# A change to a kernel

A Trainium2 kernel in raw Bass for eight cores. Each change is traced through the code before it is run; then its result is given, and at the end why.

## The inputs

From the reference program:

~~~python
D_MODEL = 2048
BATCH = 1
SEQ = 256
DEPTH = 1
DEC_BATCH = 8
DEC_SEQ = 4
PAST_LEN = 2048
PAGE_SIZE = 128
HEAD_DIM = 128
MLSTM_HEADS = 8
GDN_HEADS = 8
MLSTM_WIDTH = MLSTM_HEADS * HEAD_DIM
GDN_WIDTH = GDN_HEADS * HEAD_DIM
MIX_WIDTH = MLSTM_WIDTH + GDN_WIDTH
CONV_W = 4
N_META = 16
CHUNK = 64
D_FF = -(-8 * D_MODEL // (3 * 256)) * 256
EPS = 1e-6
IN_SIZES = (MLSTM_WIDTH,) * 4 + (MLSTM_HEADS,) * 2 + (GDN_WIDTH,) * 4 + (GDN_HEADS,) * 2
IN_COLS = sum(IN_SIZES)
kernel_name = "hymba_mlstm_gdn_decode_step"
_drawn_inputs = setup_inputs
def setup_inputs(seed: int = 0) -> dict:
    key = jax.random.key(seed)
    ks = jax.random.split(key, 32)
    f32 = jnp.float32
    nrm = lambda k, shape, s: jax.random.normal(k, shape, f32) * s
    gain = lambda k, shape: 1.0 + 0.05 * jax.random.normal(k, shape, f32)
    dt = jnp.exp(jax.random.uniform(ks[20], (DEPTH, GDN_HEADS), f32, np.log(1e-3), np.log(1e-1)))
    return {
        "x_prompt": nrm(ks[0], (BATCH, SEQ, D_MODEL), 1.0),
        "x_sample": nrm(ks[1], (DEC_BATCH, DEC_SEQ, D_MODEL), 1.0),
        "state_mlstm_C": nrm(ks[2], (DEPTH, DEC_BATCH, MLSTM_HEADS, HEAD_DIM, HEAD_DIM), 0.1),
        "state_mlstm_n": nrm(ks[3], (DEPTH, DEC_BATCH, MLSTM_HEADS, HEAD_DIM), 0.5),
        "state_mlstm_m": 2.0 + nrm(ks[4], (DEPTH, DEC_BATCH, MLSTM_HEADS), 1.0),
        "state_gdn_S": nrm(ks[5], (DEPTH, DEC_BATCH, GDN_HEADS, HEAD_DIM, HEAD_DIM), 0.05),
        "state_gdn_conv": nrm(ks[6], (DEPTH, DEC_BATCH, CONV_W - 1, 3 * GDN_WIDTH), 0.5),
        "meta_tokens": nrm(ks[7], (N_META, D_MODEL), 1.0),
        "norm_pre_mix": gain(ks[8], (DEPTH, D_MODEL)),
        "norm_post_mix": gain(ks[9], (DEPTH, D_MODEL)),
        "norm_pre_ffn": gain(ks[10], (DEPTH, D_MODEL)),
        "norm_post_ffn": gain(ks[11], (DEPTH, D_MODEL)),
        "w_in": nrm(ks[12], (DEPTH, D_MODEL, IN_COLS), D_MODEL ** -0.5),
        "mlstm_b_i": nrm(ks[13], (DEPTH, MLSTM_HEADS), 0.1),
        "mlstm_b_f": 3.0 + nrm(ks[14], (DEPTH, MLSTM_HEADS), 0.5),
        "mlstm_norm": gain(ks[15], (DEPTH, MLSTM_HEADS, HEAD_DIM)),
        "gdn_conv_w": nrm(ks[16], (DEPTH, CONV_W, 3 * GDN_WIDTH), CONV_W ** -0.5),
        "gdn_A_log": jnp.log(jax.random.uniform(ks[17], (DEPTH, GDN_HEADS), f32, 1.0, 16.0)),
        "gdn_dt_bias": jnp.log(jnp.expm1(dt)),
        "gdn_norm": gain(ks[18], (DEPTH, GDN_HEADS, HEAD_DIM)),
        "w_out": nrm(ks[19], (DEPTH, MIX_WIDTH, D_MODEL), MIX_WIDTH ** -0.5),
        "w_gate_up": nrm(ks[21], (DEPTH, D_MODEL, 2 * D_FF), D_MODEL ** -0.5),
        "w_down": nrm(ks[22], (DEPTH, D_FF, D_MODEL), D_FF ** -0.5),
    }
def setup_inputs(seed=0):
    import zlib
    import numpy as np
    out = dict(_drawn_inputs(seed))
    spreads = {}
    factors = {}
    for name, (base, spread) in spreads.items():
        noise = np.random.default_rng([zlib.crc32(name.encode()), seed]).standard_normal(out[name].shape)
        drawn = base * np.exp(spread * noise) if base else spread * noise
        out[name] = __import__('jax').numpy.asarray(drawn.astype(out[name].dtype))
    for name, factor in factors.items():
        out[name] = (out[name] * factor).astype(out[name].dtype)
    return out
~~~

## The kernel

This version passes the check below. Parts that the changes do not touch are left out, as marked.

~~~python
from contextlib import ExitStack
import numpy as np
import concourse.bass as bass
from concourse import mybir
F32 = mybir.dt.float32
F32R = mybir.dt.float32r
U8 = mybir.dt.uint8
ALU = mybir.AluOpType
ACT = mybir.ActivationFunctionType
CORES = 8
P = 128
D = 2048
KT = D // P
H = 8
# ... lines 15 to 18 left out
OWN = OWN_P + DEC
# ... lines 20 to 27 left out
LO = 64
# ... lines 29 to 55 left out
    return sum(n for _, _, n in extents(lv))
# ... lines 57 to 103 left out
class Steps:
    def __init__(self, sem, names):
        self.sem, self.names, self.done = sem, names.split(), 0
    def at(self, it, name):
        return it * len(self.names) + self.names.index(name) + 1
    def step(self, name):
        assert self.names[self.done % len(self.names)] == name, (name, self.names[self.done % len(self.names)])
        self.done += 1
        return self.sem, 1
def need(eng, *steps):
    for c, it, name in steps:
        if it >= 0:
            eng.wait_ge(c.sem, c.at(it, name))
U_OUT = 8 * H
U_FF = U_OUT + KT
# ... lines 119 to 122 left out
_at = FF_ORDER.index
# ... lines 124 to 127 left out
LAST_W = 2048 // LAST_PARTS
UNITS = U_FF + len(FF_ORDER)
OUT_ORDER = [x for h in range(H) for x in (h, H + h)]
T0, T3, GK, GV, MK, MV = 0, 3, 4, 5, 6, 7
DONE = [2, 4, 6, 8, 16, 24, 32, 40]
# ... lines 133 to 140 stand in the diff
    for u in range(UNITS):
        if u == U_OUT + early:
            turn = list(range(early, early + late)) + turn
            last += [U_OUT - 1] * late
        if u in extra:
# ... lines 146 to 153 left out
MIX_AT = U_FF + RAW_SLOTS + LATE_RAW
STATES_AT = (MIX_AT + 1, MIX_AT + 2)
RAW_PLACES = RAW_SLOTS + LATE_RAW + 1 + len(STATES_AT)
RAW_AT, RAW_BEFORE = places(RAW_SLOTS, LATE_RAW, (MIX_AT,) + STATES_AT)
RAW_USE = [RAW_AT[:u + 1].count(RAW_AT[u]) for u in range(UNITS)]
HI_AHEAD = HI_SLOTS
SPLIT = [u for u in range(UNITS) if is_split(u)]
HI_COUNT = {u: n + 1 for n, u in enumerate(SPLIT)}
# ... lines 162 to 167 stand in the diff
FIRST_ROUND = ["cols"] + ROUND
LAST_ROUND = [x + (x + 1) // 2 if isinstance(x, int) else x for x in ROUND]
ROUNDS = [FIRST_ROUND] + [ROUND] * (H - 2) + [LAST_ROUND]
def parts_before(order):
# ... lines 172 to 180 left out
def build_layer(nc, A, O):
    with ExitStack() as ctx:
        def sb(name, shape, dt=F32, c=ctx):
            return c.enter_context(nc.sbuf_tensor(name, shape, dt))
        def sem(name):
            return ctx.enter_context(nc.semaphore(name))
        raw_w = ExitStack()
        raw = [sb(f"raw{i}", [P, 2048], F32, raw_w) for i in range(RAW_SLOTS)]
# ... lines 189 to 195 left out
        raw += [sb(f"raw{RAW_SLOTS + i}", [P, 2048], F32, late_w) for i in range(LATE_RAW - 1)]
        late_w.close()
        wlo += [sb(f"wlo{RAW_SLOTS + i}", [P, 2048], F32R, late_w) for i in range(LATE_RAW - 1)]
        x_own = sb("x_own", [P, KT, OWN], F32, late_w)
        late_w.close()
        ctx.enter_context(nc.sbuf_tensor("u_room", [P, max(KT * TU, (LATE_RAW - 1) * 2048 + KT * OWN)], F32))
        early = ExitStack()
        u_own = sb("u_own", [P, KT, LO + HQ], F32R, early)
        head_sel = sb("head_sel", [H, H, P], F32, early)
        early.close()
        raw.append(sb(f"raw{len(raw)}", [P, 2048], F32, early))
        early.close()
        wlo.append(sb(f"wlo{len(wlo)}", [P, 2048], F32R, early))
        early.close()
        ctx.enter_context(nc.sbuf_tensor("early_room", [P, KT * (LO + HQ) + H * P], F32))
        wg = ExitStack()
# ... lines 212 to 217 stand in the diff
        eps_c = sb("eps_c", [P, 2])
        convw = sb("convw", [P, TAPS * 3 * H])
        conv_in = sb("conv_in", [P, 3, H, HALO])
        conv_out = sb("conv_out", [P, 3, H, 2 * HALO])
# ... lines 222 to 237 left out
        def C(name, rows=P):
            a, b = CONST_AT[name]
            return cst[0:rows, a:b]
        ident, ones, mean = C("ident"), C("ones"), C("mean")
# ... lines 242 to 248 left out
        sq = m_("sq", [P, T + OWN])
# ... lines 250 to 263 left out
        osq, g_mix, gates_zo, g_gate = l_("osq", [P, OWN]), l_("g_mix", [P, OWN]), l_("gates_zo", [P, 2, OWN]), l_("g_gate", [P, OWN])
# ... lines 265 to 267 left out
        hm, hsq, m_mix = l_("hm", [P, P]), l_("hsq", [P, P]), l_("m_mix", [P, OWN])
# ... lines 269 to 279 left out
        x_t = sb("x_t", [P, KT, TU], F32, x_ctx)
        x_ctx.close()
        f_ctx = ExitStack()
        f_ = lambda name, shape, dt=F32: sb(name, shape, dt, f_ctx)
        y_rows = f_("y_rows", [LO + OWN, D])
        u2 = f_("u2", [P, KT, LO + OWN], F32R)
# ... lines 286 to 292 stand in the diff
        extra_w.close()
        wlo.append(sb(f"wlo{len(wlo)}", [P, 2048], F32R, f_ctx))
        f_ctx.close()
        raw += raw_states
# ... lines 297 to 304 left out
        psum = ctx.enter_context(nc.psum_tensor("psum", [P, 8, 512], F32))
        raw_in = [sem(f"raw_in{i}") for i in range(RAW_PLACES)]
        last_in = [sem(f"last_in{i}") for i in range(LAST_PARTS)]
        hi_done, lo_done, unit_done = sem("hi_done"), sem("lo_done"), sem("unit_done")
        x_in = [sem(f"x_in{i}") for i in range(4)]
        norms_in, const_in, small_in, joins_in, gates_in, states_in, x_own_in = (sem(n) for n in (
            "norms_in", "const_in", "small_in", "joins_in", "gates_in", "states_in", "x_own_in"))
        stored, states_out, y_stored, ffn_pads = sem("stored"), sem("states_out"), sem("y_stored"), sem("ffn_pads")
        a_pool = Steps(sem("a_pool"), "eps upad sq0 sq1 once zst zcs pads")
        a_act = Steps(sem("a_act"), "sq2 sq3 uo ln r rc0 rc1 ea abs exp ln1 bexp iexp em eg end wl kh")
        a_dve = Steps(sem("a_dve"), "xn0 xn1 xn2 xn3 ulo gates z0 z1 z2 z3 li0 li1 yf0 yf1 yf2 an lf lb sp lfv lgv bsc gsc c t8 mx ng msc rown it wlp wls ngg kh0 kh1 kh2 kh3"
                      + " gb gown egi nb bc mo joins cols")
        a_pe = Steps(sem("a_pe"), "gates ss rc sel cols")
        ev = Steps(sem("ev"), "t tqq tqs tqz tqm")
        kv = Steps(sem("kv"), "gk gv mk mv")
        n_pe = Steps(sem("n_pe"), "tq")
        n_pool = Steps(sem("n_pool"), "padq pad save saveq samp sampq")
        n_conv = Steps(sem("n_conv"), " ".join(f"c{c}{i}" for c in "qkv" for i in range(TAPS)))
        n_dve = Steps(sem("n_dve"), "kp ks qp qs vp vs")
        n_act = Steps(sem("n_act"), "k1 k2 k3 esq v1 v2 v3")
        lvs = range(1, LEVELS)
        g_pe = Steps(sem("g_pe"), names_in(ROUND, False))
        g_act = Steps(sem("g_act"), "ln rs decx deco z1 z2 z3 vb0 vb1 vb2 osq oln ors mixhi")
        g_dve = Steps(sem("g_dve"), "bct e0 e1 e2 eo kn qn qeg nat qkd u0 t0 p1 t1 u1 kh0 kh1 p2 t2 u2 kh2 kh3 p3 t3 u3 p4 t4 u4 gate p5 t5 u5 p6 u6"
                      " w0 s1 x1 w1 s2 x2 w2 ss sp omul omix mixlo")
        g_pool = Steps(sem("g_pool"), "ui")
# ... lines 331 to 344 stand in the diff
            return lo_done, LO_COUNT[u]
        def parts_of(u):
            w = LAST_W if u == UNITS - 1 else 2048
            return [(a, a + w) for a in range(0, 2048, w)]
        def arrival(u, n):
            return (last_in[n], 16) if u == UNITS - 1 else (raw_in[RAW_AT[u]], 16 * RAW_USE[u])
        def split_hi(act, u):
            if HI_BEFORE[u] >= 0:
                act.wait_ge(unit_done, HI_BEFORE[u] + 1)
            for n, (a, b) in enumerate(parts_of(u)):
                act.wait_ge(*arrival(u, n))
                act.activation(whi[HI_AT[u]][:, a:b], raw[RAW_AT[u]][:, a:b], ACT.Copy).then_inc(hi_done, 1)
        def split_lo(eng, u):
            for n, (a, b) in enumerate(parts_of(u)):
                eng.wait_ge(hi_done, HI_COUNT[u] + n)
                eng.tensor_tensor(wlo[RAW_AT[u]][:, a:b], raw[RAW_AT[u]][:, a:b], whi[HI_AT[u]][:, a:b].bitcast(F32),
                                  ALU.subtract).then_inc(lo_done, 1)
        def split_half(dve, u, half):
            dve.wait_ge(hi_done, HI_COUNT[u])
            at = slice(1024 * half, 1024 * half + 1024)
            ins = dve.tensor_tensor(wlo[RAW_AT[u]][:, at], raw[RAW_AT[u]][:, at], whi[HI_AT[u]][:, at].bitcast(F32), ALU.subtract)
            if half:
                ins.then_inc(lo_done, 1)
# ... lines 368 to 380 left out
        by8 = lambda t: t[:, :, :].rearrange("p (b k) t -> p b k t", b=2)
        banks8 = lambda b: psum[:, b:b + 2, 0:8 * OWN].rearrange("p b (k t) -> p b k t", k=8)
        weights8 = lambda n: norms[:, n * KT:n * KT + KT].rearrange("p (b k) -> p b k", b=2).unsqueeze(3).to_broadcast([P, 2, 8, OWN])
        each_tile = lambda t: t[:, :].unsqueeze(1).to_broadcast([P, KT, OWN])
# ... lines 385 to 388 left out
        def _(sp):
            for q in range(4):
                sp.dma_start(x_t[:, 4 * q:4 * q + 4, :], A["x_t"][:, 4 * q:4 * q + 4, :]).then_inc(x_in[q], 16)
            sp.dma_start(wg_raw[:, :, :], A["w_gates"]).then_inc(gates_in, 16)
            for u in range(UNITS):
                if u == 5:
                    sp.dma_start(states[:, :, :], A["states"]).then_inc(states_in, 16)
                if u == MIX_AT:
                    sp.wait_ge(ffn_pads, 1)
                if u in STATES_AT:
                    sp.wait_ge(states_out, 16 * 2 * H)
                if RAW_BEFORE[u] >= 0:
                    sp.wait_ge(unit_done, RAW_BEFORE[u] + 1)
                if u < U_OUT:
                    src = A["w_in"][u]
                elif u < U_FF:
                    src = A["w_out"][OUT_ORDER[u - U_OUT]]
                else:
                    kind, g, i = FF_ORDER[u - U_FF]
                    src = A["w_gate_up"][8 * g + i] if kind == "gu" else A["w_down"][4 * g + i]
                for n, (a, b) in enumerate(parts_of(u)):
                    sp.dma_start(raw[RAW_AT[u]][:, a:b], src[:, a:b]).then_inc(arrival(u, n)[0], 16)
                if u == 1:
                    for dst, name in ((convw, "convw"), (conv_in, "conv_in"), (head_sel, "head_sel"), (row_c, "scan"),
                                      (valid, "valid"), (bias8, "bias8"), (mp, "m_in")):
                        src = A[name]
                        sp.dma_start(dst[tuple(slice(None) for _ in src.shape)], src).then_inc(small_in, 16)
                if RAW_BEFORE[u] == U_OUT - 1 > RAW_BEFORE[u - 1]:
# ... lines 417 to 426 stand in the diff
            pool.memset(r_own[:, :], 0.0)
            pool.memset(eps_c[:, 1:2], 1.0).then_inc(*a_pool.step("eps"))
            pool.memset(u_own[:, :, HQ:LO].bitcast(F32), 0.0).then_inc(*a_pool.step("upad"))
            for q in (0, 1):
                need(pool, (a_dve, 0, f"xn{q}"))
                pool.tensor_tensor(four(x_t, q), four(x_t, q), four(x_t, q), ALU.mult).then_inc(*a_pool.step(f"sq{q}"))
            need(pool, (a_pe, 0, "ss"))
            pool.memset(mix[:, :, OWN:LO].bitcast(F32), 0.0).then_inc(*a_pool.step("once"))
# ... lines 435 to 439 left out
            def cached_rows(h):
                need(pool, (n_conv, h - 1, "cv3"))
                pool.wait_ge(small_in, 16 * SMALL)
                pool.tensor_copy(stage_q[:, HALO + OWN_P:2 * HALO + OWN_P], conv_in[:, 0, h, :]).then_inc(*n_pool.step("padq"))
                pool.tensor_copy(stage[:, :, SAMPLE_AT - HALO:SAMPLE_AT], conv_in[:, 1:3, h, :]).then_inc(*n_pool.step("pad"))
            def last_rows(h):
                need(pool, (kv, h, "gv"))
                pool.tensor_copy(conv_out[:, 1:3, h, 0:HALO], stage[:, :, NP:NP + HALO]).then_inc(*n_pool.step("save"))
                pool.tensor_copy(conv_out[:, 0, h, 0:HALO], stage_q[:, OWN_P:OWN_P + HALO]).then_inc(*n_pool.step("saveq"))
                pool.tensor_copy(conv_out[:, 1:3, h, HALO:], stage[:, :, STAGE_W - HALO:STAGE_W]).then_inc(*n_pool.step("samp"))
                pool.tensor_copy(conv_out[:, 0, h, HALO:], stage_q[:, HQ:HQ + HALO]).then_inc(*n_pool.step("sampq"))
            def identities(h):
                need(pool, (g_pe, h - 1, "w2"))
                pool.tensor_tensor(uinv[:, 0:T], C("ident3"), C("ident3"), ALU.mult).then_inc(*g_pool.step("ui"))
            def store_states(h):
                need(pool, (g_dve, h, "sp"), (m_dve, h, "cn"))
                pool.dma_start(O["states"][:, h, :], states[:, h, :]).then_inc(states_out, 16)
                pool.dma_start(O["p_states"][:, h, :], p_states[:, h, :]).then_inc(states_out, 16)
# ... lines 458 to 464 left out
            pool.dma_start(O["m"], m_out[:, :]).then_inc(stored, 16)
# ... lines 466 to 476 left out
            pool.memset(h_st[:, :, :, OWN:LO].bitcast(F32), 0.0).then_inc(ffn_pads, 1)
            need(pool, (n_pool, H - 1, "sampq"))
            pool.dma_start(O["conv"], conv_out[:, :, :, :]).then_inc(stored, 16)
        @block.scalar
        def _(act):
            act.add_instruction(mybir.InstLoadActFuncSet(name=nc.get_next_instruction_name(), act_func_set_id=EXP_LN_SET,
                                                         engine=mybir.EngineType.Activation))
            act.dma_start(norms[:, :], A["norms"]).then_inc(norms_in, 16)
            act.dma_start(cst[:, :], A["table"]).then_inc(const_in, 16)
            def runner(own, it):
                def s(name, out, in_, fn, *needs, dep=True, **kw):
                    need(act, *needs)
                    if dep and own.done:
                        act.wait_ge(own.sem, own.done)
                    act.activation(out, in_, fn, **kw).then_inc(*own.step(name))
# ... lines 492 to 504 left out
            def own_rows(h):
                act.wait_ge(unit_done, 8 * h + T3 + 1)
# ... lines 507 to 540 left out
            split_hi(act, 8)
            split_hi(act, 9)
            swish(0, "k")
            squares_kq(0)
            split_hi(act, 10)
            swish(0, "v")
            split_hi(act, 11)
            def filling(h):
                hi = lambda g, i: (lambda: split_hi(act, 8 * g + i))
                todo = []
                if h + 1 < H:
                    todo += [(6, hi(h + 2, 0)), (9, hi(h + 2, 1)), (21, hi(h + 2, 2)), (27, hi(h + 2, 3)), (DONE[T3], lambda: own_rows(h + 1)),
# ... lines 553 to 559 stand in the diff
                        todo.pop(0)[1]()
                return go
            for h in range(H):
                go = filling(h)
                PARTS_BEFORE = parts_before(ROUNDS[h])
                g, m = runner(g_act, h), runner(m_act, h)
                b4, b5, b6, b7 = (psum[:, n, :] for n in range(4, 8))
                g("ln", sq[:, :], b4[:, 0:T + OWN], ACT.Ln, (g_pe, h, "ss"), bias=eps)
                g("rs", sq[:, :], sq[:, :], ACT.Exp, scale=-0.5)
# ... lines 569 to 572 left out
                need(act, (g_dve, h - 1, "omix"), (m_dve, h - 1, "mix"))
# ... lines 574 to 586 left out
                go(PARTS_BEFORE["x1"])
                m("hsq", hsq[0:OWN, :], hm[0:OWN, :], ACT.Square, (m_dve, h, "h"), dep=False, accum_out=h_sum[0:OWN, :])
                m("ln", h_sum[0:OWN, :], h_sum[0:OWN, :], ACT.Ln, scale=1.0 / P, bias=eps_c[0:OWN, 0:1])
# ... lines 590 to 596 left out
                g("mixhi", mix[:, H + h, 0:OWN], g_mix[:, :], ACT.Copy, (g_dve, h, "omix"), dep=False)
                m("mixhi", mix[:, h, 0:OWN], m_mix[:, :], ACT.Copy, (m_dve, h, "mix"), dep=False)
                go(99)
            def half(t, n):
                return t[:, 8 * n:8 * n + 8, :]
            def squares_of_rows(s, rows_at, at, pe_steps):
# ... lines 603 to 626 stand in the diff
                if kind == "gu" and j == 7:
                    act.wait_ge(unit_done, u + 1)
                    s("g", gu_rows[:, 0, :], psum[0:LO + OWN, 0, :], ACT.Copy, (f_pe, g - 1, "sel"), (o_act, 0, "r2"), dep=False,
                      scale=r_ffn[0:LO + OWN, :])
                if u + HI_AHEAD < UNITS:
                    split_hi(act, u + HI_AHEAD)
                if i in HIDDEN_AT:
# ... lines 634 to 636 left out
                    s("e", fe[:, :, :], gt, ACT.Exp, (f_pe, gg, "sel"), (f_dve, gg - 1, "a"), scale=-1.0)
                    s("l", fe[:, :, :], fe[:, :, :], ACT.Ln, bias=one)
                    s("s", fe[:, :, :], fe[:, :, :], ACT.Exp, scale=-1.0)
                    if gg >= 2:
                        act.wait_ge(unit_done, down_done(gg - 2))
                    s("hi", h_st[:, gg % 2, :, 0:OWN], fh[:, :, :], ACT.Copy, (f_dve, gg, "h"))
# ... lines 643 to 647 left out
        def _(pe):
            def mm(out, a, b, start=True, stop=True):
                return pe.matmul(out, a, b, start=start, stop=stop, skip_group_check=True)
            def all_tokens(out, w, k, start, stop):
                return pe.matmul(out, w, u_all[:, k, :], start=start, stop=stop)
            def own_tokens(bank, x, n, unit, at, start, stop):
                mm(psum[0:LO + n, bank, :], x[:, 0:LO + n], w_hi(unit, at, at + 512), start, False)
                return mm(psum[0:n, bank, :], x[:, 0:n], w_lo(unit, at, at + 512), False, stop)
            pe.wait_ge(const_in, 16)
            def squares(q):
# ... lines 658 to 669 left out
            squares(3).then_inc(*a_pe.step("ss"))
            def unit_part(h, part):
                i = next(i for i in range(8) if part < DONE[i])
                n, at = 8 * h + i, part - (DONE[i - 1] if i else 0)
                if i <= T3:
                    if at == 0:
                        pe.wait_ge(*lo_of(n))
# ... lines 677 to 681 left out
                    if at == 1:
                        ins.then_inc(unit_done, 1)
                    return
                bank = 0 if i in (GK, MK) else 1
                if at == 0:
                    pe.wait_ge(*arrival(n, 0))
                    need(pe, *{GK: [(kv, h - 1, "mk")], GV: [(kv, h - 1, "mv")], MK: [(kv, h, "gk")], MV: [(kv, h, "gv")]}[i])
                for k in (2 * at, 2 * at + 1):
                    ins = all_tokens(psum[:, bank, 0:TU], raw[RAW_AT[n]][:, k * P:k * P + P], k, k == 0, k == KT - 1)
                if at == 7:
                    ins.then_inc(unit_done, 1)
            def transpose_own(h):
                need(pe, (ev, h, "t"))
                for q in range(4):
                    ins = mm(psum[:, 2, q * HQ:q * HQ + HQ], q_rows[:, q * P:q * P + P], C("sel", LO + HQ))
                ins.then_inc(*n_pe.step("tq"))
# ... lines 698 to 709 stand in the diff
            for at in (0, LO):
                ins = mm(psum[at:at + HQ, 3, TU:TU + 1], r_all[0:1, TU - HQ:TU], ones[0:1, 0:1])
            ins.then_inc(*a_pe.step("rc"))
            need(pe, (a_dve, 0, "gates"), (a_act, 0, "rc1"))
            for q in range(4):
                ins = mm(psum[0:H, 3 + q, 0:TU], ident[0:4 * H, q * H:q * H + H], gates[:, :])
            ins.then_inc(*a_pe.step("sel"))
# ... lines 717 to 727 left out
            def round_steps(h):
# ... lines 729 to 733 left out
                def ss():
                    need(pe, (n_act, h, "esq"), (g_dve, h - 1, "omul"), (a_dve, 0, "cols"))
                    mm(b4[:, 0:T + OWN], ones, sq[:, :]).then_inc(*g_pe.step("ss"))
                def bc():
                    need(pe, (g_dve, h - 1, "w2"), (a_dve, 0, "egi"), (a_act, 0, "kh"))
                    pe.wait_ge(small_in, 16 * SMALL)
                    mm(b5[:, 0:B_W], head_sel[:, h, :], rows_b[:, :]).then_inc(*g_pe.step("bc"))
                def kk():
# ... lines 742 to 744 left out
                    mm(b4[0:OWN, T:T + OWN], kn[:, tokens(2)], qn[:, :]).then_inc(*g_pe.step("kk"))
# ... lines 746 to 783 left out
                def w0():
                    need(pe, (g_act, h, "vb2"), (g_dve, h, f"u{LEVELS - 1}"))
                    mm(b5[:, 0:P], uinv[:, 0:P], vb_tok[:, 0, :]).then_inc(*g_pe.step("w0"))
                def s1():
                    need(pe, (g_dve, h, "w0"))
                    mm(b6[:, 0:P], kh_tok[:, 0, :], wv[:, 0, :]).then_inc(*g_pe.step("s1"))
                def x1():
                    need(pe, (g_dve, h, "s1"))
                    mm(b4[:, 0:P], kn[:, P:2 * P], chunk[:, 0, :]).then_inc(*g_pe.step("x1"))
                def w1():
                    need(pe, (g_dve, h, "x1"))
                    mm(b5[:, P:2 * P], uinv[:, P:2 * P], vb_tok[:, 1, :]).then_inc(*g_pe.step("w1"))
                def s2():
                    need(pe, (g_dve, h, "w1"))
                    mm(b6[:, P:2 * P], kh_tok[:, 1, :], wv[:, 1, :]).then_inc(*g_pe.step("s2"))
                def x2():
# ... lines 800 to 802 left out
                    mm(b4[OWN_P:OWN, 0:P], kn[:, OWN0 + OWN_P:T], S_in).then_inc(*g_pe.step("x2"))
                def w2():
                    need(pe, (g_dve, h, "x2"))
                    mm(b5[0:OWN, 2 * P:3 * P], uinv[0:OWN, 2 * P:T], vb_tok[0:OWN, 2, :]).then_inc(*g_pe.step("w2"))
                def o():
                    need(pe, (g_dve, h, "w2"))
                    a = P + OWN
                    mm(b4[:, a:a + OWN], wv[0:OWN, 2, :], dec_own[0:OWN, :], True, False)
                    mm(b4[:, a:a + OWN_P], chunk[:, 1, :], qeg[:, 0:OWN_P], False, False)
                    mm(b4[:, a + OWN_P:a + OWN], S_in, qeg[:, OWN_P:OWN], False, True).then_inc(*g_pe.step("o"))
                def st():
                    mm(b6[:, 2 * P:3 * P], kh_tok[0:OWN, 2, :], wv[0:OWN, 2, :])
                    mm(b6[:, 3 * P:4 * P], kh_tok[0:OWN, 3, :], wv[0:OWN, 2, :]).then_inc(*g_pe.step("st"))
                def ms():
                    need(pe, (g_act, h, "osq"))
                    mm(b4[:, P + 2 * OWN:P + 3 * OWN], mean, osq[:, :]).then_inc(*g_pe.step("ms"))
# ... lines 819 to 833 left out
                def m_num():
# ... lines 835 to 838 left out
                    mm(b7[OWN_P:OWN, 0:CN], qi[:, :], states[:, h, 0:CN], False, True).then_inc(*m_pe.step("num"))
                def m_st():
# ... lines 841 to 843 left out
                    mm(b7[:, CN:2 * CN], kw[0:OWN, 3, :], v_tok[0:OWN, 2, :]).then_inc(*m_pe.step("st"))
# ... lines 845 to 847 left out
                steps = dict(cols=token_columns, ss=ss, bc=bc, kk=kk, trv=trv, trk=trk, w0=w0, s1=s1, x1=x1, w1=w1, s2=s2, x2=x2, w2=w2, o=o, st=st, ms=ms,
                             m_trk=m_trk, m_sc=m_sc, m_trv=m_trv, m_num=m_num, m_st=m_st, m_tro=m_tro)
                for lv in lvs:
                    steps[f"p{lv}"], steps[f"q{lv}"] = p(lv), q(lv)
                return steps
            for h in range(H):
                last = h == H - 1
                steps, part = round_steps(h), 0
                for x in ROUNDS[h]:
                    if not isinstance(x, int):
                        steps[x]()
                        continue
                    for part in range(part, min(part + x, 4 * (KT - 2) if last else DONE[MV])):
                        if last:
                            out_part(part // 4, part % 4)
                        else:
                            if part == TQ_AT:
# ... lines 865 to 886 stand in the diff
                    for j in range(4):
                        ins = mm(psum[:, 2 + half, j * OWN:j * OWN + OWN], gu_rows[:, half, j * P:j * P + P], C("sel", LO + OWN)[:, 0:OWN])
                ins.then_inc(*f_pe.step("sel"))
            for i, (kind, g, j) in enumerate(FF_ORDER):
# ... lines 891 to 896 stand in the diff
                        k = 2 * j + kk
                        for half in range(2):
                            ins = own_tokens(half, u2[:, k, :], OWN, u, 1024 * kk + 512 * half, k == 0, k == KT - 1)
                else:
                    if j == 0:
                        need(pe, (f_dve, g, "lo"))
                    for n in range(4):
                        if n and u == UNITS - 1:
                            ins.then_inc(unit_done, 1)
                            lo, count = lo_of(u)
# ... lines 907 to 920 stand in the diff
            def runner(own, it):
                def s(name, op, *args, dep=True, **kw):
                    if dep and own.done:
                        dve.wait_ge(own.sem, own.done)
                    op(*args, **kw).then_inc(*own.step(name))
# ... lines 926 to 929 left out
            for q in range(4):
                dve.wait_ge(x_in[q], 16)
                for k in range(4 * q, 4 * q + 4):
                    ins = ts(u_all[:, k, :], x_t[:, k, :], norms[:, k:k + 1], None, ALU.mult)
                ins.then_inc(*a_dve.step(f"xn{q}"))
            need(dve, (a_act, 0, "uo"))
            a("ulo", tt, u_own[:, :, LO:LO + HQ], u_all[:, :, TU - HQ:TU], u_own[:, :, 0:HQ].bitcast(F32), ALU.subtract)
# ... lines 937 to 986 left out
            def take(h, i):
                dve.wait_ge(unit_done, 8 * h + i + 1)
# ... lines 989 to 1037 left out
            split_lo(dve, 10)
            take(0, MK)
            silu(0, "v")
            split_lo(dve, 11)
            take(0, MV)
            def filling(h):
                lo = lambda g, i, half: (lambda: split_half(dve, 8 * g + i, half))
                conv = lambda g, c, taps: (lambda: convolve(g, c, taps))
                todo = []
                if h + 1 < H:
                    todo += [(8, lo(h + 2, 0, 0)), (10, lo(h + 2, 0, 1)), (11, lo(h + 2, 1, 0)), (13, lo(h + 2, 1, 1)),
                             (22, lo(h + 2, 2, 0)), (24, lo(h + 2, 2, 1)), (31, lo(h + 2, 3, 0)), (34, lo(h + 2, 3, 1)),
                             (14, conv(h + 1, "q", range(TAPS))), (17, lambda: take(h + 1, GK)), (18, conv(h + 1, "k", (0, 1))),
                             (19, conv(h + 1, "k", (2, 3))), (23, lambda: silu(h + 1, "k")), (25, lambda: take(h + 1, GV)),
# ... lines 1052 to 1059 stand in the diff
                        todo.pop(0)[1]()
                return go
            for h in range(H):
                go, before = filling(h), parts_before(ROUNDS[h])
                b4, b5, b6, b7 = (psum[:, n, :] for n in (4, 5, 6, 7))
                g, m = runner(g_dve, h), runner(m_dve, h)
                PT, UT = 0, T // 2
                col = lambda t, q, rows=P: cols[0:rows, t, q, h:h + 1]
                kept = lambda k, n=OWN: bct[:, k:k + n]
                cap_own = lambda t: C("cap_own")[:, t * OWN:t * OWN + OWN]
                group = lambda n: C("group", OWN)[:, n:n + 1]
                if h == 0:
                    need(dve, (a_pe, 0, "cols"))
                    a("cols", copy, cols[:, :, :, :].rearrange("p t q h -> p (t q h)"), psum[:, 7, 0:3 * GATE_COLS * H])
# ... lines 1074 to 1177 left out
                g("ss", stt, states[:, h, CN:CNS], states[:, h, CN:CNS], kept(K_EG + OWN - 1, 1), b6[:, 3 * P:4 * P], ALU.mult, ALU.add, dep=False)
                g("sp", stt, p_states[:, h, CN:CNS], chunk[:, 1, :], kept(K_EG + OWN_P - 1, 1), b6[:, 2 * P:3 * P], ALU.mult, ALU.add, dep=False)
                need(dve, (m_pe, h, "st"))
                m("cp", copy, p_states[:, h, 0:CN], b7[:, 0:CN], dep=False)
                m("cn", stt, states[:, h, 0:CN], states[:, h, 0:CN], kept(K_IN + DEC - 1, 1), b7[:, CN:2 * CN], ALU.mult, ALU.add, dep=False)
                go(before["ms"])
                need(dve, (g_act, h, "ors"))
                g("omul", stt, g_mix[:, :], b4[:, P + OWN:P + 2 * OWN], norms[:, 4 * KT + H + h:4 * KT + H + h + 1], osq[:, :], ALU.mult, ALU.mult, dep=False)
                g("omix", tt, g_mix[:, :], g_mix[:, :], g_gate[:, :], ALU.mult)
                need(dve, (m_pe, h, "tro"))
# ... lines 1188 to 1218 stand in the diff
                if kind == "gu" and j == 7:
                    dve.wait_ge(unit_done, u + 1)
                    need(dve, (f_pe, g - 1, "sel"))
                    need(dve, (o_act, 0, "r2"))
                    runner(f_dve, g)("u", ts, gu_rows[:, 1, :], psum[0:LO + OWN, 1, :], r_ffn[0:LO + OWN, :], None, ALU.mult, dep=False)
                if i in HIDDEN_AT:
# ... lines 1225 to 1228 left out
                    s("a", tt, fa[:, :, :], fe[:, :, :], by_j(2), ALU.mult)
                    s("h", tt, fh[:, :, :], fa[:, :, :], by_j(3), ALU.mult)
                    need(dve, (f_act, gg, "hi"))
                    s("lo", tt, h_st[:, gg % 2, :, LO:LO + OWN], fh[:, :, :], h_st[:, gg % 2, :, 0:OWN].bitcast(F32), ALU.subtract)
                if u + HI_AHEAD < UNITS:
                    split_lo(dve, u + HI_AHEAD)
            e = runner(e_dve, 0)
# ... lines 1236 to 1247 stand in the diff
def lay_out(inputs):
    g = lambda name: np.asarray(inputs[name])
    table, _, joins, scan, head_sel = constant_tables()
    w = g("w_in")[0]
# ... lines 1252 to 1278 left out
    for core in range(CORES):
# ... lines 1280 to 1291 left out
def put_together(results):
    y = [r["y_t"].transpose(1, 0, 2).reshape(D, OWN).T for r in results]
    C = lambda s: s[:, :, 0:P].transpose(1, 0, 2)
    n = lambda s: s[:, :, P].T
    S = lambda s: s[:, :, CN:].transpose(1, 0, 2)
# ... lines 1297 to 1304 left out
def kernel(**inputs):
# ... lines 1306 to 1310 left out
    O = {name: nc.dram_tensor(f"out_{name}", shape, F32, kind="ExternalOutput").ap() for name, shape in OUTPUTS.items()}
# ... lines 1312 to 1314 left out
~~~

## The check

Each version is built for the chip and then run in the instruction-level simulator with its race detector on. The run must end, and the outputs must be finite and agree with the reference within bounds. A version can fail by a data race, a semaphore race, a deadlock, NaN or inf, wrong values, a read of memory that it has not written, or a refusal by the build. The simulator fills memory that was never written with NaN and refuses most reads of bytes that still belong to an earlier tile.

## Change 1, to the kernel above

~~~diff
--- before.py
+++ after.py
@@ -133,8 +133,9 @@
 TQ_AT = 10
 RAW_SLOTS, HI_SLOTS = 8, 4
 LATE_RAW = 3
+PLAIN_OUT = (5, 8, 11, 13)
 def is_split(u):
-    return u >= U_OUT or u % 8 <= T3
+    return u % 8 <= T3 if u < U_OUT else u - U_OUT not in PLAIN_OUT
 def places(early, late, extra=()):
     where, before, last = [], [], [-1] * early
     turn = list(range(early))
@@ -162,6 +163,7 @@
 HI_AT = {u: n % HI_SLOTS for n, u in enumerate(SPLIT)}
 HI_BEFORE = {u: SPLIT[n - HI_SLOTS] if n >= HI_SLOTS else -1 for n, u in enumerate(SPLIT)}
 LO_COUNT = HI_COUNT
+OUT_TURN = {u - U_OUT: 4 * (HI_BEFORE[u] - U_OUT) + 4 for u in range(U_OUT, U_FF + 2) if is_split(u) and HI_BEFORE[u] >= U_OUT}
 ROUND = ["bc", "ss", 2, "kk", "trk", 2, "p1", 1, "q1", 2, "p2", 1, "q2", 3, "p3", 1, "q3", "trv", "m_trk", "m_sc", 2,
          "p4", 1, "q4", 3, "p5", 1, "q5", "m_trv", 2, "p6", 1, "q6", "m_num", 2,
          "w0", 1, "s1", 1, "x1", 2, "w1", 1, "s2", 1, "x2", 2, "w2", 1, "o", "st", "m_st", 2, "ms", "m_tro", 99]
@@ -212,6 +214,7 @@
         wg_raw = sb("wg_raw", [P, KT, 4 * H], F32, wg)
         wg.close()
         mix = sb("mix", [P, KT, LO + OWN], F32R)
+        mix_plain = sb("mix_plain", [P, len(PLAIN_OUT), OWN])
         cst = sb("cst", [P, CONST_W])
         joins = sb("joins", [P, 2 * LEVELS, T // 2], U8)
         norms = sb("norms", [P, 4 * KT + 2 * H])
@@ -286,7 +289,7 @@
         h_st = f_("h_st", [P, 2, 4, LO + OWN], F32R)
         gu_rows = f_("gu_rows", [LO + OWN, 2, 512])
         x1, zw, zsq = f_("x1", [P, KT, OWN]), f_("zw", [P, KT, OWN]), f_("zsq", [P, KT, OWN])
-        zr, sums, sums2 = f_("zr", [P, OWN]), f_("sums", [P, OWN]), f_("sums2", [P, LO + OWN])
+        zr, sums, sums2 = f_("zr", [P, OWN]), f_("sums", [P, 2, OWN]), f_("sums2", [P, LO + OWN])
         fe, fa, fh = f_("fe", [P, 4, OWN]), f_("fa", [P, 4, OWN]), f_("fh", [P, 4, OWN])
         extra_w = ExitStack()
         raw.append(sb(f"raw{len(raw)}", [P, 2048], F32, extra_w))
@@ -331,14 +334,15 @@
         m_pe = Steps(sem("m_pe"), names_in(ROUND, True))
         m_act = Steps(sem("m_act"), "exp v01 v2 absd hsq ln rs mixhi")
         m_dve = Steps(sem("m_dve"), "e0 e1 e2 kw0 kw1 kw2 kw3 pm qi dmax drec h hr cp cn mix mixlo")
-        o_act = Steps(sem("o_act"), "rows0 rows2 sq0 sq1 ln r uhi sqx ln2 r2")
-        o_dve = Steps(sem("o_dve"), "rows1 rows3 sum zw zr x1 uw ulo sum2 sum3")
+        o_act = Steps(sem("o_act"), "rows0 rows2 sq0 sq1 ln r uhia uhib sqx ln2 r2")
+        o_dve = Steps(sem("o_dve"), "rows1 rows3 suma zwa sumb zwb zra xa uwa zrb xb uloa uwb ulob sum2 sum3")
+        o_bank = Steps(sem("o_bank"), "b0 b1 b2")
         o_pe = Steps(sem("o_pe"), "sel0 sel1 sel2 sel3 ss ss2")
         f_act = Steps(sem("f_act"), "g e l s hi")
         f_dve = Steps(sem("f_dve"), "u a h lo")
         f_pe = Steps(sem("f_pe"), "sel")
         e_act = Steps(sem("e_act"), "rows0 rows2 sq0 sq1 ln r")
-        e_dve = Steps(sem("e_dve"), "rows1 rows3 sum zw zr y")
+        e_dve = Steps(sem("e_dve"), "rows1 rows3 suma zwa sumb zwb zra ya zrb yb")
         e_pe = Steps(sem("e_pe"), "sel0 sel1 sel2 sel3 ss")
         block = ctx.enter_context(nc.Block())
         def lo_of(u):
@@ -417,10 +421,11 @@
                     sp.dma_start(x_own[:, :, :], A["x_own"]).then_inc(x_own_in, 16)
                 if u == 4:
                     sp.dma_start(join_masks[:, :, :], A["joins"]).then_inc(joins_in, 16)
-            need(sp, (e_dve, 0, "y"))
-            sp.dma_start(O["y_t"], zw[:, :, :]).then_inc(y_stored, 16)
+            for n, name in enumerate("ab"):
+                need(sp, (e_dve, 0, "y" + name))
+                sp.dma_start(O["y_t"][:, 8 * n:8 * n + 8, :], zw[:, 8 * n:8 * n + 8, :]).then_inc(y_stored, 16)
             sp.wait_ge(stored, 16 * 2)
-            sp.wait_ge(y_stored, 16)
+            sp.wait_ge(y_stored, 16 * 2)
         @block.gpsimd
         def _(pool):
             pool.memset(eps_c[:, 0:1], EPS)
@@ -553,7 +558,7 @@
                              (TQ_AT + 1, lambda: own_columns(h + 1)), (20, lambda: swish(h + 1, "k")), (24, lambda: squares_kq(h + 1)),
                              (28, lambda: swish(h + 1, "v"))]
                 else:
-                    todo += [(4 * x - 12, lambda x=x: split_hi(act, U_OUT + x)) for x in range(HI_AHEAD, KT + 2)]
+                    todo += [(OUT_TURN[x], lambda x=x: split_hi(act, U_OUT + x)) for x in OUT_TURN]
                 todo.sort(key=lambda x: x[0])
                 def go(n):
                     while todo and todo[0][0] <= n:
@@ -603,24 +608,26 @@
                 for n in (0, 2):
                     if rows_at:
                         act.wait_ge(unit_done, UNITS + n)
+                    else:
+                        need(act, (o_bank, 0, f"b{n}"))
                     s(f"rows{n}", y_rows[:, 512 * n:512 * n + 512], psum[0:LO + OWN, rows_at + n, :], ACT.Copy, dep=False)
                 for n in range(2):
                     s(f"sq{n}", half(zsq, n), psum[:, at + n, 0:8 * OWN].rearrange("p (k t) -> p k t", k=8), ACT.Square,
                       (pe_steps, 0, f"sel{2 * n + 1}"), dep=False)
             o = runner(o_act, 0)
-            act.wait_ge(unit_done, U_FF)
             need(act, (n_pool, H - 1, "sampq"))
             squares_of_rows(o, 0, 4, o_pe)
             o("ln", zr[:, :], psum[:, 6, 0:OWN], ACT.Ln, (o_pe, 0, "ss"), scale=1.0 / KT, bias=eps)
             o("r", zr[:, :], zr[:, :], ACT.Exp, scale=-0.5)
-            o("uhi", u2[:, :, 0:OWN], zw[:, :, :], ACT.Copy, (o_dve, 0, "uw"))
+            for n, half_name in enumerate("ab"):
+                o("uhi" + half_name, half(u2, n)[:, :, 0:OWN], half(zw, n), ACT.Copy, (o_dve, 0, "uw" + half_name), dep=False)
             o("sqx", zsq[:, :, :], x1[:, :, :], ACT.Square, dep=False)
             for u in range(U_FF - 2, U_FF):
                 split_hi(act, u + HI_AHEAD)
             for i, (kind, g, j) in enumerate(FF_ORDER):
                 u = U_FF + i
                 s = runner(f_act, g)
-                if i == 2:
+                if i == 5:
                     rows = slice(0, LO + OWN)
                     o("ln2", r_ffn[rows, :], psum[rows, 6, 0:1], ACT.Ln, (o_pe, 0, "ss2"), scale=1.0 / KT, bias=eps_c[rows, 0:1])
                     o("r2", r_ffn[rows, :], r_ffn[rows, :], ACT.Exp, scale=-0.5)
@@ -698,12 +705,17 @@
             def out_part(x, bank):
                 u = U_OUT + x
                 if bank == 0:
-                    pe.wait_ge(*lo_of(u))
+                    pe.wait_ge(*(lo_of(u) if is_split(u) else arrival(u, 0)))
                 h = x // 2
                 need(pe, (g_dve, h, "mixlo"), (m_dve, h, "mixlo"), (kv, H - 1, "mv"), (ev, H - 1, "tqm"), (a_pool, 0, "once"))
-                ins = own_tokens(bank, mix[:, OUT_ORDER[x], :], OWN, u, 512 * bank, x == 0, x == KT - 1)
+                if is_split(u):
+                    ins = own_tokens(bank, mix[:, OUT_ORDER[x], :], OWN, u, 512 * bank, x == 0, x == KT - 1)
+                else:
+                    ins = mm(psum[0:OWN, bank, :], mix_plain[:, PLAIN_OUT.index(x), :], raw[RAW_AT[u]][:, 512 * bank:512 * bank + 512], False, False)
                 if bank == 3:
                     ins.then_inc(unit_done, 1)
+                elif x == KT - 1:
+                    ins.then_inc(*o_bank.step(f"b{bank}"))
             for part in range(DONE[T0]):
                 unit_part(0, part)
             need(pe, (a_act, 0, "r"))
@@ -865,22 +877,25 @@
                                 transpose_own(h + 1)
                             unit_part(h + 1, part)
                         part += 1
-            for x in (KT - 2, KT - 1):
-                for bank in range(4):
+            def to_channels(n, bank, counter, act_rows, dve_rows):
+                need(pe, (dve_rows if n % 2 else act_rows, 0, f"rows{n}"))
+                for k in range(4 * n, 4 * n + 4):
+                    ins = mm(psum[:, bank + k // 8, (k % 8) * OWN:(k % 8) * OWN + OWN], y_rows[:, k * P:k * P + P], C("sel", LO + OWN)[:, 0:OWN])
+                ins.then_inc(*counter.step(f"sel{n}"))
+            def mean_square(bank, counter, dve_steps):
+                for half in "ab":
+                    need(pe, (dve_steps, 0, "sum" + half))
+                    ins = mm(psum[:, bank, 0:OWN], mean, sums[:, "ab".index(half), :], half == "a", half == "b")
+                ins.then_inc(*counter.step("ss"))
+            for bank in range(4):
+                for x in (KT - 2, KT - 1):
                     out_part(x, bank)
-            def to_channels(bank, counter, act_rows, dve_rows):
-                for n in range(4):
-                    need(pe, (dve_rows if n % 2 else act_rows, 0, f"rows{n}"))
-                    for k in range(4 * n, 4 * n + 4):
-                        ins = mm(psum[:, bank + k // 8, (k % 8) * OWN:(k % 8) * OWN + OWN], y_rows[:, k * P:k * P + P], C("sel", LO + OWN)[:, 0:OWN])
-                    ins.then_inc(*counter.step(f"sel{n}"))
-            def mean_square(bank, counter, name):
-                mm(psum[:, bank, 0:OWN], mean, sums[:, :]).then_inc(*counter.step(name))
-            to_channels(4, o_pe, o_act, o_dve)
-            need(pe, (o_dve, 0, "sum"))
-            mean_square(6, o_pe, "ss")
+                if bank >= 2:
+                    to_channels(bank - 2, 4, o_pe, o_act, o_dve)
+            for n in (2, 3):
+                to_channels(n, 4, o_pe, o_act, o_dve)
+            mean_square(6, o_pe, o_dve)
             pe.wait_ge(ffn_pads, 1)
-            need(pe, (o_dve, 0, "ulo"))
             def hidden(g):
                 need(pe, (f_act, g, "g"), (f_dve, g, "u"), (f_dve, g - 1, "h"))
                 for half in range(2):
@@ -891,6 +906,8 @@
                 u = U_FF + i
                 pe.wait_ge(*lo_of(u))
                 if kind == "gu":
+                    if g == 0 and j in (0, 4):
+                        need(pe, (o_dve, 0, "uloa" if j == 0 else "ulob"))
                     if j == 0:
                         need(pe, (f_act, g - 1, "g"), (f_dve, g - 1, "u"))
                     for kk in range(2):
@@ -907,14 +924,14 @@
                             pe.wait_ge(lo, count + n)
                         ins = own_tokens(4 + n, h_st[:, g % 2, j, :], OWN, u, 512 * n, g == 0 and j == 0, g == FG - 1 and j == 3)
                 ins.then_inc(unit_done, 1)
-                if i == 1:
+                if i == 4:
                     need(pe, (o_dve, 0, "sum3"))
                     mm(psum[0:LO + OWN, 6, 0:1], sums2[:, :], mean[:, 0:1]).then_inc(*o_pe.step("ss2"))
                 if i in HIDDEN_AFTER:
                     hidden(HIDDEN_AFTER[i])
-            to_channels(0, e_pe, e_act, e_dve)
-            need(pe, (e_dve, 0, "sum"))
-            mean_square(2, e_pe, "ss")
+            for n in range(4):
+                to_channels(n, 0, e_pe, e_act, e_dve)
+            mean_square(2, e_pe, e_dve)
         @block.vector
         def _(dve):
             copy, tt, ts, stt = dve.tensor_copy, dve.tensor_tensor, dve.tensor_scalar, dve.scalar_tensor_tensor
@@ -1052,8 +1069,8 @@
                              (26, conv(h + 1, "v", (0, 1))), (27, conv(h + 1, "v", (2, 3))), (30, lambda: silu(h + 1, "v")),
                              (33, lambda: take(h + 1, MK)), (99, lambda: take(h + 1, MV))]
                 else:
-                    todo += [(4 * x - 11 + 2 * half, lambda x=x, half=half: split_half(dve, U_OUT + x, half))
-                             for x in range(HI_AHEAD, KT + 2) for half in range(2)]
+                    todo += [(OUT_TURN[x] + 1 + 2 * half, lambda x=x, half=half: split_half(dve, U_OUT + x, half))
+                             for x in OUT_TURN if x < KT for half in range(2)]
                 todo.sort(key=lambda x: x[0])
                 def go(n):
                     while todo and todo[0][0] <= n:
@@ -1188,31 +1205,54 @@
                 m("mix", stt, m_mix[:, :], b7[:, TRO:TRO + OWN], norms[:, 4 * KT + h:4 * KT + h + 1], gates_zo[:, 1, :], ALU.mult, ALU.mult, dep=False)
                 go(before["m_tro"] + 4)
                 need(dve, (g_act, h, "mixhi"))
-                g("mixlo", tt, mix[:, H + h, LO:LO + OWN], g_mix[:, :], mix[:, H + h, 0:OWN].bitcast(F32), ALU.subtract, dep=False)
+                if 2 * h + 1 in PLAIN_OUT:
+                    g("mixlo", copy, mix_plain[:, PLAIN_OUT.index(2 * h + 1), :], g_mix[:, :], dep=False)
+                else:
+                    g("mixlo", tt, mix[:, H + h, LO:LO + OWN], g_mix[:, :], mix[:, H + h, 0:OWN].bitcast(F32), ALU.subtract, dep=False)
                 need(dve, (m_act, h, "mixhi"))
-                m("mixlo", tt, mix[:, h, LO:LO + OWN], m_mix[:, :], mix[:, h, 0:OWN].bitcast(F32), ALU.subtract, dep=False)
+                if 2 * h in PLAIN_OUT:
+                    m("mixlo", copy, mix_plain[:, PLAIN_OUT.index(2 * h), :], m_mix[:, :], dep=False)
+                else:
+                    m("mixlo", tt, mix[:, h, LO:LO + OWN], m_mix[:, :], mix[:, h, 0:OWN].bitcast(F32), ALU.subtract, dep=False)
                 go(99)
-            def sum_squares(s, name, out):
-                s(name, dve.tensor_reduce, out, zsq[:, :, :].rearrange("p k t -> p t k"), mybir.AxisListType.X, ALU.add, dep=False)
+            def half(t, n):
+                return t[:, 8 * n:8 * n + 8, :]
+            def sum_squares(s, name, out, squares):
+                s(name, dve.tensor_reduce, out, squares.rearrange("p k t -> p t k"), mybir.AxisListType.X, ALU.add, dep=False)
+            half_bank = lambda b: psum[:, b, 0:8 * OWN].rearrange("p (k t) -> p k t", k=8)
+            half_weights = lambda n, h: norms[:, n * KT + 8 * h:n * KT + 8 * h + 8].unsqueeze(2).to_broadcast([P, 8, OWN])
+            half_tile = lambda t: t[:, :].unsqueeze(1).to_broadcast([P, 8, OWN])
+            def squares_and_weights(s, steps, bank, weights):
+                for n, name in enumerate("ab"):
+                    need(dve, (steps, 0, f"sq{n}"))
+                    sum_squares(s, "sum" + name, sums[:, n, :], half(zsq, n))
+                    s("zw" + name, tt, half(zw, n), half_bank(bank + n), half_weights(weights, n), ALU.mult, dep=False)
             o = runner(o_dve, 0)
+            need(dve, (n_pool, H - 1, "sampq"))
+            split_half(dve, U_FF, 0)
+            need(dve, (o_bank, 0, "b1"))
+            o("rows1", copy, y_rows[:, 512:1024], psum[0:LO + OWN, 1, :], dep=False)
+            split_half(dve, U_FF, 1)
             dve.wait_ge(unit_done, U_FF)
-            need(dve, (n_pool, H - 1, "sampq"))
-            for n in (1, 3):
-                o(f"rows{n}", copy, y_rows[:, 512 * n:512 * n + 512], psum[0:LO + OWN, n, :], dep=False)
-            need(dve, (o_act, 0, "sq1"))
-            sum_squares(o, "sum", sums[:, :])
-            o("zw", tt, by8(zw), banks8(4), weights8(1), ALU.mult, dep=False)
+            o("rows3", copy, y_rows[:, 1536:2048], psum[0:LO + OWN, 3, :], dep=False)
+            squares_and_weights(o, o_act, 4, 1)
             need(dve, (o_act, 0, "r"))
-            o("zr", tt, zw[:, :, :], zw[:, :, :], each_tile(zr), ALU.mult)
             dve.wait_ge(x_own_in, 16)
-            o("x1", tt, x1[:, :, :], zw[:, :, :], x_own[:, :, :], ALU.add)
-            o("uw", tt, by8(zw), by8(x1), weights8(2), ALU.mult)
-            need(dve, (o_act, 0, "uhi"))
-            o("ulo", tt, u2[:, :, LO:LO + OWN], zw[:, :, :], u2[:, :, 0:OWN].bitcast(F32), ALU.subtract)
+            o("zra", tt, half(zw, 0), half(zw, 0), half_tile(zr), ALU.mult)
+            o("xa", tt, half(x1, 0), half(zw, 0), half(x_own, 0), ALU.add)
+            o("uwa", tt, half(zw, 0), half(x1, 0), half_weights(2, 0), ALU.mult)
+            o("zrb", tt, half(zw, 1), half(zw, 1), half_tile(zr), ALU.mult, dep=False)
+            o("xb", tt, half(x1, 1), half(zw, 1), half(x_own, 1), ALU.add)
+            need(dve, (o_act, 0, "uhia"))
+            o("uloa", tt, half(u2, 0)[:, :, LO:LO + OWN], half(zw, 0), half(u2, 0)[:, :, 0:OWN].bitcast(F32), ALU.subtract, dep=False)
+            o("uwb", tt, half(zw, 1), half(x1, 1), half_weights(2, 1), ALU.mult, dep=False)
+            split_lo(dve, U_FF + 1)
+            need(dve, (o_act, 0, "uhib"))
+            o("ulob", tt, half(u2, 1)[:, :, LO:LO + OWN], half(zw, 1), half(u2, 1)[:, :, 0:OWN].bitcast(F32), ALU.subtract, dep=False)
+            split_lo(dve, U_FF + 2)
             need(dve, (o_act, 0, "sqx"))
-            sum_squares(o, "sum2", sums2[:, 0:OWN])
-            sum_squares(o, "sum3", sums2[:, LO:LO + OWN])
-            split_lo(dve, U_FF + 2)
+            sum_squares(o, "sum2", sums2[:, 0:OWN], zsq[:, :, :])
+            o("sum3", copy, sums2[:, LO:LO + OWN], sums2[:, 0:OWN])
             split_lo(dve, U_FF + 3)
             for i, (kind, g, j) in enumerate(FF_ORDER):
                 u = U_FF + i
@@ -1236,12 +1276,11 @@
             for n in (1, 3):
                 dve.wait_ge(unit_done, UNITS + n)
                 e(f"rows{n}", copy, y_rows[:, 512 * n:512 * n + 512], psum[0:LO + OWN, 4 + n, :], dep=False)
-            need(dve, (e_act, 0, "sq1"))
-            sum_squares(e, "sum", sums[:, :])
-            e("zw", tt, by8(zw), banks8(0), weights8(3), ALU.mult)
+            squares_and_weights(e, e_act, 0, 3)
             need(dve, (e_act, 0, "r"))
-            e("zr", tt, zw[:, :, :], zw[:, :, :], each_tile(zr), ALU.mult)
-            e("y", tt, zw[:, :, :], zw[:, :, :], x1[:, :, :], ALU.add)
+            for n, name in enumerate("ab"):
+                e("zr" + name, tt, half(zw, n), half(zw, n), half_tile(zr), ALU.mult, dep=False)
+                e("y" + name, tt, half(zw, n), half(zw, n), half(x1, n), ALU.add)
 OUTPUTS = {"y_t": (P, KT, OWN), "states": (P, H, CNS), "p_states": (P, H, CNS), "conv": (P, 3, H, 2 * HALO), "m": (H, 2)}
 def by_tiles(w):
     return w.reshape(KT, P, w.shape[1]).transpose(1, 0, 2)
~~~

### Trace

1. Diff in order.
 - `PLAIN_OUT = (5, 8, 11, 13)` and `is_split`: four output units are no longer split; SPLIT, HI_AT, HI_BEFORE and HI_COUNT shift.
 - `OUT_TURN`: the turns at which the last head splits units.
 - `mix_plain` is new (F32, four tiles); `sums` gains a second half.
 - Step lists o_act, o_dve and e_dve are renamed; `o_bank` (b0 b1 b2) is new.
 - SP stores y in two halves and waits for 32 on `y_stored`.
 - Act: OUT_TURN schedule, o_bank waits, `uhia`/`uhib`, `ln2` at i == 5.
 - PE: plain branch in `out_part`, bank-major last two units, `to_channels` per n, `mean_square` over two halves, ulo waits at j 0 and 4, `ss2` at i == 4.
 - DVE: `mixlo` becomes a copy for plain tiles; the output and final tails run by halves.

2. Do the plain indices agree between writer and reader? `OUT_ORDER[x]` is h for x = 2h and H + h for x = 2h + 1. Units 5, 11 and 13 are the gdn tiles of heads 2, 5 and 6, written under `2 * h + 1 in PLAIN_OUT`; unit 8 is the mlstm tile of head 4, under `2 * h in PLAIN_OUT`. PE waits for both mixlo steps of h = x // 2. The copies read `g_mix` and `m_mix` after the mixhi waits; act ran mixhi after omix or mix, so the sources are complete.

3. Split order. Split x: 0,1,2,3,4,6,7,9,10,12,14,15,16,17. HI_BEFORE for 4,6,7,9,10,12,14,15,16,17 is 0,1,2,3,4,6,7,9,10,12, so turns are 4,8,12,16,20,28,32,40,44,52. The old turn 4x - 12 is the same formula for consecutive units. The PE issues 56 parts in the last round, so unit 12 completes without head 7's mix. Unit 17 therefore gets its whi slot. DVE takes x < KT there, then U_FF in two halves, U_FF+1, +2, +3: `lo_done` keeps the SPLIT order that HI_COUNT numbers.

4. Plain matmul operands: `mix_plain` [128, OWN] F32 against 512 F32 columns of raw, output one bank, `False, False`. Unit 0 starts each bank and unit 15 closes it; both are split. Rows 0:OWN accumulate the full product, the same sum the three-term form approximates. `all_tokens` already multiplies F32 raw data. Arrival is `raw_in[RAW_AT[u]]` at 16 * RAW_USE, and the slot is reloaded only after unit_done, incremented at bank 3. Closed.

5. Bank-major tail. Order: (14,b0),(15,b0)->b0, then b1, b2, `sel0`, bank 3 of 14 and 15 with unit_done each, `sel1`, `sel2`, `sel3`. Does PE wait on act in a circle? `rows0` needs b0 and sampq, both earlier; `rows2` needs b2, issued before `sel0`. `rows1` needs b1 after half 0 of U_FF, whose hi was made in go(99). `rows3` needs unit_done U_FF, given before `sel1`. No circle.

6. PSUM banks. Act reads bank 0 while PE writes 1 or 2; DVE reads bank 1 while PE writes 2 or 3. sel0 and sel1 fill bank 4, sel2 and sel3 bank 5. `sq0` waits for sel1, `zwa` for sq0, `zwb` for sq1, so act and DVE never share bank 4 or 5. Does head 7 still use bank 4 at sel0? PE passed both mixlo waits of head 7, which follow omul. Clear. `ss2` at bank 6 precedes the down products there; its reader `r2` precedes the j == 7 evacuations.

7. y_rows is now written before unit_done U_FF. The old fence implied mixlo of head 7 through PE's waits; b0 comes from unit 15 and carries the same waits. `mix` and `mix_plain` lie outside f_ctx.

8. DVE step order against the list: rows1 rows3 suma zwa sumb zwb zra xa uwa zrb xb uloa uwb ulob sum2 sum3. It matches, numbers 1 to 16. e_dve: rows1 rows3 suma zwa sumb zwb zra ya zrb yb, also matching.

9. Same-engine dependences by number, since a runner with `dep=False` waits for nothing of its own. `zra` (7) waits for 6. `xa` (8) waits for 7. `uwa` (9) waits for 8. `zrb` (10), dep=False, reads zw half 1 from zwb (6), covered by earlier waits. `xb` (11) waits for 10. `uloa` (12), dep=False, reads zw half 0 from uwa (9), covered by xb's wait and by uhia.

10. `uwb` (13): `o("uwb", tt, half(zw, 1), half(x1, 1), half_weights(2, 1), ALU.mult, dep=False)`. It reads x1 half 1, written by `xb` (11). Which wait shows 11? The waits between them are only `need(dve, (o_act, 0, "uhia"))`. Act's uhia waited for `uwa`, value 9, and is itself dep=False. No other DVE wait stands before uwb; `split_lo(dve, U_FF + 1)` comes after it. The highest o_dve value known is 10. The read of x1 half 1 is unordered with its write.

11. Does the in-order queue order them? The Trainium skill's VectorE page says the DRAIN is no data-visibility fence and that a same-engine read-after-write needs a semaphore. It also says one intervening op removed the stale read in measurement, and `uloa` is such an op; that speaks for the value being right on silicon, not for an ordering that a detector accepts. The old code had `uw` with its default dep wait after `x1`.

12. Remaining readers. `ulob` reads zw half 1 after uhib, which waited for 13. `sqx` follows uhib, so x1 is complete. `sum3` has its own wait for sum2. In the final part, `zra` with dep=False reads zwa (4): act's r follows PE ss, which waited for sumb (5). `ya` waits for 7, covering zwb before `zrb`; `yb` waits for 9. SP stores each half after its y step.

13. PE i == 4 waits for sum3. DVE reaches it after U_FF+2's hi, which act issues after sqx, without needing PE beyond `ss`. U_FF+3 follows sum3. No hang.

14. Space: mix_plain adds 4 tiles of OWN floats, a few hundred bytes. The total depends on lines left out.

15. Weighing: all orderings close except those between `xb` and `uwb`. That missing wait is static and holds on every schedule. The forecast is a data race reported there; the remaining chance is that the detector accepts queue order past an intervening VectorE instruction.

Verdict before the run: it fails with a data race (chance of passing: 13 in 100).

### Result

The version failed with a data race.

~~~text
RaceCondition: Single-core race (core 0)
READ(x1) without proper synchronization with prior op WRITE(x1) which is DVE instruction #847, but this READ is only synchronized with DVE instructions through #846.
Prior Instruction I-7843 : DVE TensorTensor wait:S[o_dve]>=10 out=[dt.float32@x1_set+288:[[576, 128], [1, 288]]] in=[dt.float32@zw_set+288:[[576, 128], [1, 288]], dt.float32@x_own_set+288:[[576, 128], [1, 288]]] op=AluOpType.add  update:S[o_dve]++1
Current Instruction I-7846 : DVE TensorTensor out=[dt.float32@zw_set+288:[[576, 128], [1, 288]]] in=[dt.float32@x1_set+288:[[576, 128], [1, 288]], dt.float32@norms_set+40:[[80, 128], [1, 8], [0, 36]]] op=AluOpType.mult  update:S[o_dve]++1
~~~

## Trying a fix

Step 10 found it: DVE #847 is `xb`, eleventh on `o_dve`, writing x1 half 1 (+288); I-7846 is `uwb`, ordered only through #846, `zrb`. A repair can make `uwb` wait for at least 11; its own runner wait (12) does. No printed sibling repeats it.

~~~diff
--- before.py
+++ after.py
@@ -1246,5 +1246,5 @@
             need(dve, (o_act, 0, "uhia"))
             o("uloa", tt, half(u2, 0)[:, :, LO:LO + OWN], half(zw, 0), half(u2, 0)[:, :, 0:OWN].bitcast(F32), ALU.subtract, dep=False)
-            o("uwb", tt, half(zw, 1), half(x1, 1), half_weights(2, 1), ALU.mult, dep=False)
+            o("uwb", tt, half(zw, 1), half(x1, 1), half_weights(2, 1), ALU.mult)
             split_lo(dve, U_FF + 1)
             need(dve, (o_act, 0, "uhib"))
~~~

With the default `dep`, `uwb` waits for `o_dve` at 12, so `xb` at 11 is complete before x1 half 1 is read. The awaited `uloa` stands earlier in the same queue and depends on nothing later, so no cycle or count change arises. The other halves keep their waits. The remaining risk is a second fault hidden behind this race, in the later feed-forward and final steps or in left-out lines. Chance of passing: 86 in 100.

The patched version passed the check.

The run confirms that the wait restored to `uwb` closes the reported race and leaves no second failure in this check; the patched version was not run on a chip. It is a cure with real ordering, though 12 also covers `uloa`, where 11 would suffice. It gives up the option of issuing `uwb` before `uloa` completes and keeps the split halves. An explicit wait on `o_dve` for 11 before `uwb` would also mend it.

## Why change 1 failed

The rule comes from the message and the code's counters: a read on DVE must be synchronized with the earlier write on the same engine, and queue order is not enough. Before the change, `o("uw", ...)` kept its default wait directly after `x1`.

For a chip the case is open. The Trainium skill's VectorE page says a same-engine read-after-write needs a semaphore, yet it measured that one intervening op removed the stale read, and `uloa` intervenes. Not run on a chip.

The trace in hindsight. The forecast was right, and by the real cause, which step 10 found. The doubt left in step 15, whether the detector accepts queue order past an intervening instruction, is settled by the message: it does not. The patched version passed, so nothing else that this check catches stood behind the missing wait.

Step 6 is false in "its reader `r2`": bank 6 is read by `ln2`, through `psum[rows, 6, 0:1]`, while `r2` reads only `r_ffn`. Its "precedes the down products there" rests on `FF_ORDER`, which is left out. Step 5 places the hi of U_FF "in go(99)". Its turn is 44, and the parts that `LAST_ROUND` lists before "x1" already add up to 44, so `go(PARTS_BEFORE["x1"])` should make it earlier, if `parts_before`, which is left out, counts so. The no-circle conclusion stands either way.

To carry over. When a chain of VectorE steps is split into interleaved halves with `dep=False`, check for each read the highest own-counter value already waited for, directly or through another engine, against the writer's step number. An instruction placed between the two orders them only if it carries a wait that covers the write or is an explicit drain.
